# A change to a kernel

A Trainium2 kernel in raw Bass. Each change is traced through the code before it is run; then its result is given, and at the end why.

## The inputs

From the reference program:

~~~python
D_MODEL = 1024
BATCH = 1
SEQ = 512
DEPTH = 2
N_MEM = 256
NORM_EPS = 1e-6
NEG_INF = -1e30
ATTN_BLOCK = 128
LRU_WIDTH = 1024
LRU_BLOCKS = 16
LRU_BLOCK_DIM = LRU_WIDTH // LRU_BLOCKS
CONV_WIDTH = 4
LRU_C = 8.0
LRU_A_MIN = 0.9
LRU_A_MAX = 0.999
DIL_GROUPS = ((128, 1), (512, 4), (2048, 16))
DIL_HEADS = 4
DIL_HEAD_DIM = 128
DIL_WIDTH = DIL_HEADS * DIL_HEAD_DIM
DIL_QKV = len(DIL_GROUPS) * DIL_WIDTH
MEM_HEADS = 4
MEM_HEAD_DIM = 64
MEM_WIDTH = MEM_HEADS * MEM_HEAD_DIM
NSA_HEADS = 16
NSA_KV_GROUPS = 2
NSA_HEADS_PER_GROUP = NSA_HEADS // NSA_KV_GROUPS
NSA_HEAD_DIM = 64
NSA_WIDTH = NSA_HEADS * NSA_HEAD_DIM
NSA_KV = NSA_KV_GROUPS * NSA_HEAD_DIM
CMP_BLOCK = 32
CMP_STRIDE = 16
SLC_BLOCK = 64
SLC_TOP_N = 8
WIN_SIZE = 512
PHI_HIDDEN = 256
SEL_FORCE = 1e6
N_EVEN = (DEPTH + 1) // 2
N_ODD = DEPTH // 2
HAWK_IN_SPLITS = (LRU_WIDTH, LRU_WIDTH, DIL_QKV, DIL_QKV, DIL_QKV, DIL_WIDTH, MEM_WIDTH, MEM_WIDTH)
HAWK_IN = sum(HAWK_IN_SPLITS)
MEM_LEN = 256
def setup_inputs(seed=0):
    out = dict(first_inputs(seed))
    for name, value in second_inputs(seed + 1).items():
        if name != "x":
            out[name + "_2"] = value
    return out
def setup_inputs(seed=0):
    import zlib
    import numpy as np
    out = dict(_drawn_inputs(seed))
    spreads = {}
    factors = {'hawk_norm': 5.693,
     'hawk_gate_a_b': 8.0,
     'hawk_gate_x_b': 8.0,
     'hawk_mem_norm': 8.0,
     'nsa_norm': 7.273,
     'nsa_pe_k': 8.0,
     'nsa_pe_v': 2.949,
     'nsa_mem_norm': 8.0,
     'mem_2': 3.609,
     'lambda_q1_2': 4.649,
     'lambda_k1_2': 4.924,
     'lambda_q2_2': 8.0,
     'lambda_k2_2': 6.804,
     'diff_subln_g_2': 38.924,
     'w_mem_kv_2': 3.529,
     'w_br_mem_2': 3.528,
     'router_bias_2': 6.895}
    for name, (base, spread) in spreads.items():
        noise = np.random.default_rng([zlib.crc32(name.encode()), seed]).standard_normal(out[name].shape)
        drawn = base * np.exp(spread * noise) if base else spread * noise
        out[name] = __import__('jax').numpy.asarray(drawn.astype(out[name].dtype))
    for name, factor in factors.items():
        out[name] = (out[name] * factor).astype(out[name].dtype)
    return out
~~~

## The kernel

This version passes the check below. Parts that the changes do not touch are left out, as marked.

~~~python
import itertools
from collections import namedtuple
from contextlib import ExitStack, contextmanager
import concourse.bass as bass
import numpy as np
from concourse import mybir
F32 = mybir.dt.float32
F32R = mybir.dt.float32r
I32 = mybir.dt.int32
ALU = mybir.AluOpType
ACT = mybir.ActivationFunctionType
AX_X = mybir.AxisListType.X
P = 128
BANK = 512
SEQ = 512
TT = SEQ // P
D = 1024
DK = D // P
N_MEM = 256
MT = N_MEM // P
# ... lines 21 to 26 left out
DIL_GROUPS, DIL_HEADS, DIL_HD = 3, 4, 128
# ... lines 28 to 30 left out
NSA_COLS = dict(q=0, kc=1024, vc=1152, ks=1280, vs=1408, kw=1536, vw=1664, gates=1792, z=1840, qm=2864, zm=3120)
NSA_HEADS, NSA_GROUPS, NSA_HD = 16, 2, 64
CMP_BLOCK, CMP_STRIDE = 32, 16
# ... lines 34 to 40 left out
N_EXPERTS, N_EGROUPS, PER_GROUP, D_FF = 16, 4, 4, 512
MAX_OVER = 7
# ... lines 43 to 50 left out
def bag(**values):
    return namedtuple("Names", list(values))(**values)
class Chip:
    late = None
    ps = ident = columns = w_slots = col = fetched = n_fetched = early = n_early = expert_fetched = router_loaded = mem_inv = None
@contextmanager
def stage(nc, *names):
    sems, every, number = {}, [], next(stages)
    for name in names:
        base, _, n = name.partition("*")
        made = [nc.alloc_semaphore(f"{base}_{number}_{i}") for i in range(int(n or 1))]
        every += made
        sems[base] = made if n else made[0]
    with nc.Block() as block:
        yield block, bag(**sems)
    if every:
        nc.clear_and_free_semaphores(every)
    nc.all_engine_barrier()
@contextmanager
def Tensors(nc):
    with ExitStack() as stack:
        def make(name, shape, dtype=F32):
            size = 4 * int(np.prod(shape[1:]))
            gap = (LINE_AT - (nc.sbuf_base + 31) // 32 * 32) % LINE if size >= LINE // 2 else 0
            if gap:
                stack.enter_context(nc.sbuf_tensor(f"gap_{next(tensors_made)}", [P, gap // 4], F32))
            t = stack.enter_context(nc.sbuf_tensor(f"{name}_{next(tensors_made)}", shape, dtype))
            places[t.name] = (nc, nc.sbuf_base - 4 * int(np.prod(shape[1:])))
            return t
        yield make
# ... lines 81 to 84 left out
def pairs(eng, n, first=0):
# ... lines 86 to 103 left out
    return bag(hi=sb(f"{name}_hi", [P, k, n]), lo=sb(f"{name}_lo", [P, k, n]))
# ... lines 105 to 108 left out
def idle_products(pe, m, n, bank=7):
# ... lines 110 to 125 left out
    return bag(hi=hi, lo=lo, ks=ks, product=product, y=y, free=free, at=at, begun=begun, loaded=16 * len(spans), loads=loads(lo, 0, ks),
               second=loads(weight_part(m, 1)[1], *second))
def load_head(sp, s, head):
    for i, dst, src in head.loads:
# ... lines 130 to 134 left out
        if rows is None or n in rows:
# ... lines 136 to 140 left out
        if rows is None or n in rows:
# ... lines 142 to 147 left out
    for i, dst, src in head.second:
# ... lines 149 to 177 left out
    ps = m.ps
    Chunk = namedtuple("Chunk", "job c per tile low turn wn read")
    plan, tiles, lows, turns, weighted, read = [], 0, 0, 0, 0, 0
# ... lines 181 to 207 left out
        at = (first_bank(n) + j) * BANK
# ... lines 209 to 212 left out
        bank = (first_bank(n) + j) * BANK
        kind, col, w, first_col, toks_of = job["kind"], j * P, job["width"], 0, [j]
# ... lines 215 to 217 left out
        for at, t in enumerate(toks_of if kind == "N" else [0]):
# ... lines 219 to 423 left out
        return bag(product=lambda pe, j: products(pe, left, j, 1), take=lambda act, j: job["take"](act, bank_of(left, j), c, j),
                   at=leave)
def take_T(dst, func=ACT.Copy, first=0, per=4, scale=1.0):
    return lambda act, bank, c, j: act.activation(dst[:, per * c + (first + j), :], bank, func, scale=scale)
def take_N(dst, func=ACT.Copy, width=512):
# ... lines 429 to 444 left out
    return bag(g=sb("norm_gain", [P, D]), b=sb("norm_shift", [P, D]), scratch=sb("norm_rows", [P, TT, D]), dump=sb("norm_squares", [P, 2, D]),
               sums=sb("sums", [P, TT, 2]), opened=sb("opened", [P, 1]),
               **{n: sb(n, [P, TT]) for n in ("minus_mean", "squares", "var", "root", "inv")})
# ... lines 448 to 488 left out
def output_product(nc, m, yT, w, x, head, y_hi, rescale=1.0, rider=None, norm=None, rms=None):
    K = len(yT)
# ... lines 491 to 499 left out
        before = t_.scratch[:, TT - 1, :] if norm else None
# ... lines 501 to 707 left out
def running(values):
    return [0] + list(itertools.accumulate(values))
def unit_counts(units):
    return bag(pieces=running(len(u["pieces"]) for u in units),
               chunks=running(len(u["chunks"]) for u in units),
               dve_copies=running(sum(c["by"] == "dve" for c in u["chunks"]) for u in units),
               act_copies=running(sum(c["by"] == "act" for c in u["chunks"]) for u in units),
               products=running(u.get("products") is not None for u in units),
               closed=running(u["closes"] for u in units),
               scaled=running(len(u["pieces"]) if u["scales"] else 0 for u in units),
               mixed=running(len(u["pieces"]) if u["mixes"] else 0 for u in units))
def piece(mms, at, n, col, stat=0, parts=1, ready=None):
    return bag(mms=mms, at=at, n=n, col=col, stat=stat, parts=parts, ready=ready)
def unit(kind, pieces, chunks, closes=True, scales=True, mixes=False, **more):
    return dict(more, kind=kind, pieces=pieces, chunks=chunks, closes=closes, scales=scales, mixes=mixes)
def column_attention(nc, m, units, n_sets, lag, n_buf, n_slots, mode, tables=None, finish_by="dve", minus_lam=None,
                     zero_rows=(), zeros=None, loads=(), idle=(), head=None, n_keys=2, cmp_scores=None, carry=None):
    ps = m.ps
    n_units = len(units)
    cnt = unit_counts(units)
    outs = [k for k, u in enumerate(units) if u.get("finish")]
# ... lines 729 to 731 left out
    quads = tables.get("build_quad") if tables else None
# ... lines 733 to 736 left out
        places_ = [room[b // 3][:, (b % 3) * width:(b % 3 + 1) * width] for b in range(min(6, n_buf + n_keys))]
# ... lines 738 to 740 left out
        ntop, total, wt = (sb(x, [P, n_slots, 16 if quads else TT]) for x in ("minus_top", "total", "weight"))
        cmp_keys = sb("cmp_by_key", [P, 2, SEQ]) if quads else None
        cmp_rows = sb("cmp_rows", [P, len(cmp_scores), SEQ]) if cmp_scores else None
# ... lines 744 to 746 left out
        def e(k, p):
            return e_of[k % n_buf][:, p.col:p.col + p.n]
# ... lines 749 to 794 left out
            def scores(k):
                if k >= n_sets:
                    ready = s.scanned if units[k - n_sets]["kind"] != "plain" else s.exp_done
                    pe.wait_ge(ready, cnt.pieces[k - n_sets + 1])
                if units[k]["kind"] == "cmp":
                    q = units[k]["quad"]
                    pe.wait_ge(s.cmp_copied, q + 1)
                    for t in range(TT):
                        mm = pe.transpose(ps[:, t * P:(t + 1) * P], cmp_rows[:, q, t * P:(t + 1) * P], m.ident[:, :])
                    mm.then_inc(s.scores_ready, 1)
                    return
                for p in units[k]["pieces"]:
                    for out, mms in p.mms:
                        for i, (left, right) in enumerate(mms):
                            mm = pe.matmul(out, left, right, start=i == 0, stop=i == len(mms) - 1)
                    mm.then_inc(s.scores_ready, 1)
# ... lines 811 to 870 left out
            def link(ins):
                nonlocal count
                count += 1
                ins.then_inc(s.step, 1)
                dve.wait_ge(s.step, count)
# ... lines 876 to 935 left out
                        dve.tensor_tensor(w_, w_, u["gate"], ALU.mult).then_inc(s.weighed, 1)
# ... lines 937 to 948 left out
                        dve.tensor_copy(key_place(k, c), ps[:, c["at"]:c["at"] + c["n"]]).then_inc(s.copied_dve, 1)
# ... lines 950 to 1020 left out
            def build(head):
                if head >= tables.get("n_rows", 2):
                    pool.wait_ge(s.scanned, tables["free"](head, cnt))
                tables["build"](pool, head).then_inc(s.tabled, 1)
            def build_quad(q):
                if q >= 2:
                    pool.wait_ge(s.scanned, tables["free_quad"](q, cnt))
                quads(pool, q).then_inc(s.quad_tabled, 1)
# ... lines 1029 to 1064 left out
def causal_chunks(base, first="dve", second="dve", third="act"):
# ... lines 1066 to 1081 left out
    units = []
# ... lines 1083 to 1094 left out
def gated_by(yT, first=0):
# ... lines 1096 to 1111 left out
    units = []
    for h in range(MEM_HEADS):
        base = base_of(h)
        def products(even_keys, odd_keys, cmp_keys, n=h // 2):
# ... lines 1116 to 1129 left out
def lru_rider(sb, m, a, xa, yT, steps):
    K = LRU // P
# ... lines 1132 to 1134 left out
    blocks = [sb("blocks_a", [P, K, P]), sb("blocks_x", [P, K, P])]
# ... lines 1136 to 1191 left out
        return dict(kind="G", chunks=1, width=BANK, parts=range(4), ready=ready, product=product, before=before, take=take)
# ... lines 1193 to 1244 left out
        def job(name, chunks, width, kind, take, skip=0):
# ... lines 1246 to 1290 left out
    return bag(head=next_head, rows=places[xT.hi.name][1], mem_rows=places[xT.lo.name][1] + 4 * D)
# ... lines 1292 to 1297 left out
    placed, at = [], 0
# ... lines 1299 to 1305 left out
def normed_columns(nc, m, x, gain, xT, mem, mem_gain, memT, rows, pieces, blank=(), start=None):
# ... lines 1307 to 1411 left out
def nsa_columns(nc, m, rows, xT, mem_rows, memT, head, blank):
    gain, mem_gain = m.col["nsa_norm"], m.col["nsa_mem_norm"]
    with stage(nc, "turned", "taken", "split") as (block, s):
# ... lines 1415 to 1436 left out
        def _(act):
            for k in range(2 * DK):
                act.wait_ge(s.turned, full(k))
                to, g = (xT, gain) if k < DK else (memT, mem_gain)
                act.activation(as_r(to.hi[:, k % DK, :]), place(k), ACT.Copy, scale=g[:, k % DK:k % DK + 1]).then_inc(s.taken, 1)
        @block.vector
        def _(dve):
            for k in range(2 * DK):
                dve.wait_ge(s.taken, full(k))
                to, g = (xT, gain) if k < DK else (memT, mem_gain)
# ... lines 1447 to 1453 left out
NEAR_COL = (0, 128, 384, 640)
NEAR_ORDER = ((1, 2), (2, 2), (3, 4), (0, 4))
def near_chunks(base):
    return [dict(by="dve", at=base, n=512, dst=0,
                 turns=[(NEAR_COL[0], base), (NEAR_COL[1], base + P), (NEAR_COL[1] + P, base + 2 * P), (NEAR_COL[2], base + 3 * P)]),
            dict(by="act", at=base + 512, n=384, dst=512,
                 turns=[(NEAR_COL[2] + P, base + 512), (NEAR_COL[3], base + 512 + P), (NEAR_COL[3] + P, base + 512 + 2 * P)])]
def plain_scores(out, q, k):
    return [(out, [(q, k)])]
def dilated(nc, m, a, qT, kT, v, yT, spare, head, carry):
    slopes = alibi_slopes(DIL_GROUPS * DIL_HEADS)
    with Tensors(nc) as sb:
        at = (0, 256, 256 + SEQ, 256 + 2 * SEQ)
# ... lines 1467 to 1469 left out
        def build(pool, h):
            for g in range(DIL_GROUPS):
                ins = pool.tensor_scalar(rows[h % 2][g], dist[g], -slopes[4 * g + h], 1.0, ALU.mult, ALU.mult)
            return ins
        units = []
# ... lines 1475 to 1508 left out
def compress(nc, m, a, kc, vc, k_cmp, v_cmp, gates, tables):
# ... lines 1510 to 1513 left out
    with Tensors(nc) as sb, stage(nc, "w1_loaded*8", "w2_loaded", "tables_loaded", "zeroed", "embedded", "sums_ready", "sums_taken", "turned",
# ... lines 1515 to 1537 left out
        def _(pe):
# ... lines 1539 to 1546 left out
            for i in range(2):
                for k in range(n_pos):
                    if k % 4 == 0:
                        pe.wait_ge(s.w1_loaded[4 * i + k // 4], 16)
                    blocks = flat(src[i][:, :, :])[:, 2 * k:2 * k + CMP_STRIDE * (rows - 1) + 1:CMP_STRIDE]
# ... lines 1552 to 1599 left out
        def _(act):
            for i in range(2):
                act.wait_ge(s.sums_ready, i + 1)
                act.activation(sums[0:rows, i, :], m.ps[0:rows, (2 + i) * BANK:(2 + i) * BANK + PHI], ACT.Copy).then_inc(s.sums_taken, 1)
            for n in range(4):
                act.wait_ge(s.offset, n + 1)
                blocks = m.ps[:, (4 + n) * BANK:(4 + n) * BANK + NSA_GROUPS * per_group].rearrange("p (g n) -> p g n", n=per_group)
# ... lines 1607 to 1613 left out
def stack_halves(dst, per, scale=1.0):
# ... lines 1615 to 1625 left out
    return bag(hi=hi, low=low)
# ... lines 1627 to 1633 left out
    return bag(hi=hi, low=low)
def twice_halves(dst, per=1):
# ... lines 1636 to 1648 left out
    return bag(hi=hi, low=low)
def take_values(vs, vw, gates):
    def take(act, bank, c, j):
        for n, dst in enumerate((vs, vw)):
# ... lines 1653 to 1659 left out
def nsa_layer(nc, m, a, x, moe, ready):
# ... lines 1661 to 1663 left out
    with Tensors(nc) as sb:
        yT = sb("nsa_yT", [P, NSA_OUT // P, SEQ])
        with Tensors(nc) as sb1:
# ... lines 1667 to 1671 left out
            gates = sb1("gates", [P, TT, 3 * NSA_HEADS])
            qms, kms, vm = memory_rooms(m)
            with Tensors(nc) as sb2:
                xT = columns_pair(sb2, "nsa_xT", DK, SEQ)
                memT = columns_pair(sb2, "memT", DK, N_MEM)
                keys = dict(job("kc", 1, 512, "M", None), spans=[(0, NSA_COLS["kc"], 3 * P), (3 * P, NSA_COLS["kw"], P)])
# ... lines 1678 to 1696 left out
            v_cmp = sb1("v_cmp", [P, NSA_GROUPS, 2, P])
            tables = bag(causal=sb1("causal", [P, SEQ]), cmp_tab=sb1("cmp_tab", [P, TT, 32]), zeros=sb1("zeros", [P, D]))
            compress(nc, m, a, kc, vc, k_cmp, v_cmp, gates, tables)
            y = [yT[:, k, :] for k in range(NSA_OUT // P)]
# ... lines 1701 to 1707 stand in the diff
            next_head = head_start(m, a["w_in_2"][0], IN2["cb"], hi, lo, 4, None, (4, 4))
            output_product(nc, m, y, a["nsa_w_out"][0], x, head, y_hi, rider=tables_rider(sb1, m, a),
                           rms=bag(head=next_head, gain=tables.zeros[:, :], gain_row=a["final_norm"].rearrange("(a n) -> a n", a=1),
# ... lines 1711 to 1715 left out
PAIR_FREE = {0: 1, 3: 2, 1: 4, 2: 6, 4: 8}
MEM_SCANS = ((0, 0, 0), (1, 0, 1536), (0, 2, 512), (1, 2, 2048))
MEM_FREE = {0: 1, 3: 2, 1: 3, 4: 4}
def pair_chunks():
    def turns(c, tiles, base):
        return [(c, CAUSAL_COL[t] + j * P, CAUSAL_KEYS[j] - base + (t - j) * P) for j in tiles for t in range(j, TT)]
    return [bag(bank=5, by="act", turns=turns(0, (0,), 0), copies=[(0, 0, 0, 512)]),
            bag(bank=6, by="dve", turns=turns(1, (0,), 0), copies=[(1, 0, 0, 512)]),
            bag(bank=5, by="act", turns=turns(0, (1, 3), 512), copies=[(0, 512, 0, 512)]),
            bag(bank=6, by="dve", turns=turns(1, (1, 3), 512), copies=[(1, 512, 0, 512)]),
            bag(bank=6, by="dve", turns=turns(0, (2,), 1024) + turns(1, (2,), 768), copies=[(0, 1024, 0, 256), (1, 1024, 256, 256)])]
def mem_chunks():
    return [bag(bank=5 + c, by="dve" if c else "act", turns=[(c, t * N_MEM + j * P, t * P) for t in range(TT)], copies=[(c, j * 512, 0, 512)])
            for j in range(MT) for c in range(2)]
def nsa_units():
    units = []
# ... lines 1732 to 1739 stand in the diff
                                 free={b: ("scanned", n) for b, n in PAIR_FREE.items()}))
    return units
def nsa_attention(nc, m, a, qs, ks, kw, k_cmp, vs, vw, v_cmp, gates, yT, moe, tables, memory, head, cmp_rows):
    causal, cmp_tab, zeros = tables
    qms, kms, vm = memory
    ps, units, width = m.ps, nsa_units(), 1280
    n_units = len(units)
# ... lines 1747 to 1765 stand in the diff
            return e(i, c)[:, CAUSAL_COL[t]:CAUSAL_COL[t] + (t + 1) * P]
        def e_mem(i, c, t, n=1):
# ... lines 1768 to 1782 stand in the diff
                sp.dma_start(dram.rearrange("(b p) d -> p b d", p=P),
                             zeros[:, :].unsqueeze(1).broadcast_to([P, MAX_BLOCKS, D])).then_inc(s.cleared, 16)
            sp.wait_ge(s.scored, marks[unit_at["pair", 3, 1] + 1])
            load_head(sp, s, head)
            sp.wait_ge(s.turned, all_chunks[n_units - 2])
# ... lines 1788 to 1790 left out
        def _(pe):
            last_use = {}
            def bank_free(bank):
                if bank in last_use:
# ... lines 1795 to 1800 stand in the diff
                        pair = 2 * q + i // 2
                        mm = pe.matmul(ps[32 * i:32 * i + 32, (4 + q) * BANK:(5 + q) * BANK], k_cmp[:, q // 2, i % 2, :],
                                       as_r(qs[:, 2 * pair + part, :]).bitcast(F32), start=part == 0, stop=part == 1)
                mm.then_inc(s.cmp_made, 1)
            def pair_scores(i):
                u = units[i]
                k, g = (kw if u.branch else ks), u.quad // 2
                for n, pair in enumerate(DIFF_PAIRS):
# ... lines 1809 to 1811 left out
                    if n == 3:
                        pe.wait_ge(s.scored, marks[i] + 4)
                    for step in range(3):
                        for c, t, at in pair:
# ... lines 1816 to 1819 left out
                            if step == 2:
                                mm.then_inc(s.scored, 1)
            def mem_scores(i):
                for c, t0, at in MEM_SCANS:
                    h = 2 * units[i].pair + c
                    bank_free(at // BANK)
                    for t in (t0, t0 + 1):
                        for part in range(2):
                            to = at + (t - t0) * N_MEM
# ... lines 1829 to 1842 stand in the diff
                u = units[i]
                for n in which:
                    if n >= len(u.chunks):
                        return
                    chunk = u.chunks[n]
                    pe.wait_ge(s.scaled, sides[i] + max(c for c, _, _ in chunk.turns) + 1)
                    before = [c.by for c in u.chunks[:n]]
                    if chunk.bank == 5:
                        pe.wait_ge(s.copied_act, by_act[i] + before.count("act"))
                    elif by_dve[i] + before.count("dve"):
                        pe.wait_ge(s.copied_dve, by_dve[i] + before.count("dve"))
                    for c, col, at in chunk.turns:
                        mm = pe.transpose(ps[:, chunk.bank * BANK + at:chunk.bank * BANK + at + P], e(i, c)[:, col:col + P], m.ident[:, :])
                    mm.then_inc(s.turned, 1)
            def out(half, col, n):
# ... lines 1858 to 1865 stand in the diff
                    if outs[i] and u.branch == (u.kind == "mem"):
                        pe.wait_ge(s.out_taken, outs[i])
                halves = [slice(64 * c, 64 * c + 64) for c in range(2)]
                if u.kind == "mem":
                    for c in range(2):
                        mm = pe.matmul(out(halves[c], 0, SEQ), vm[:, part, u.pair, 128 * c:128 * c + 64], keys[i % 2][c][:, part * 512:(part + 1) * 512],
                                       start=part == 0, stop=part == 1)
                    if part:
                        mm.then_inc(s.multiplied, 1)
# ... lines 1875 to 1881 stand in the diff
                        mm = pe.matmul(out(halves[c], j * P, n), v[:, j, g, 64:128], keys[i % 2][c][:, CAUSAL_KEYS[j]:CAUSAL_KEYS[j] + n], start=False,
                                       stop=u.branch == 1 and j == 2)
                if part:
                    mm.then_inc(s.multiplied, 1)
            def head_row(n):
                pe.wait_ge(s.head_split, head.ks + n + 1)
# ... lines 1888 to 1904 stand in the diff
                    product(i - 3, 0)
                if 2 <= i < n_units + 2:
# ... lines 1907 to 1909 left out
                if 2 <= i < n_units + 2:
                    turn(i - 2, (4,))
                if i == n_units + 1:
                    head_row(1)
        @block.vector
        def _(dve):
            count = 0
            def link(ins):
                nonlocal count
                count += 1
                ins.then_inc(s.step, 1)
                dve.wait_ge(s.step, count)
            def scan(i, which):
                u = units[i]
                if u.kind == "pair":
                    if which[0] == 0:
                        dve.wait_ge(s.tabled, 2 * u.pair + 2)
                    for n in which:
                        c, t, at, ready = PAIR_SCANS[n]
                        dve.wait_ge(s.scored, marks[i] + ready)
                        dve.tensor_tensor_reduce(e_piece(i, c, t), ps[:, at:at + (t + 1) * P], rows[:, (2 * u.pair + c) % 4, SEQ - (t + 1) * P:SEQ],
                                                 -1.0, 3.0e38, ALU.add, ALU.min, stat(ntop, i, c, t)).then_inc(s.scanned, 1)
                elif u.kind == "mem":
                    for n in which:
                        if n < 4:
                            c, t, at = MEM_SCANS[n]
# ... lines 1936 to 1970 stand in the diff
            def finish(i):
# ... lines 1972 to 1979 stand in the diff
                if i < n_units:
                    scan(i, (0, 1))
                if i >= 4:
# ... lines 1983 to 1988 stand in the diff
                    scan(i, (2, 3, 4, 5))
                if 2 <= i < n_units + 2:
                    copy(i - 2, 1)
                if i < n_units:
# ... lines 1993 to 1998 stand in the diff
            def exponent(i, which):
                u = units[i]
                for n in which:
                    if u.kind == "pair":
                        c, t, at, ready = PAIR_SCANS[n]
                        act.wait_ge(s.scanned, marks[i] + n + 1)
                        act.activation(e_piece(i, c, t), e_piece(i, c, t), ACT.Exp, bias=stat(ntop, i, c, t), scale=-1.0,
                                       accum_out=stat(total, i, c, t)).then_inc(s.exped, 1)
                    elif u.kind == "mem" and n < 4:
# ... lines 2008 to 2010 left out
                        act.wait_ge(s.scanned, marks[i] + n + 1)
                        for t in (t0, t0 + 1):
# ... lines 2013 to 2039 stand in the diff
                    exponent(i, (2, 3, 4, 5))
                if i >= 2:
                    copy(i - 2, 1)
                if i < n_units:
# ... lines 2044 to 2047 left out
                if rows_now and rows_now[0] < len(head.y):
                    act.wait_ge(s.out_taken, outs[unit_at["pair", rows_now[-1], 1] + 1])
                elif rows_now:
                    act.wait_ge(s.scored, marks[unit_at["pair", 5, 1] + 1])
                round_head(act, s, head, rows_now)
        @block.gpsimd
        def _(pool):
            def build(h):
                if h >= 4:
# ... lines 2057 to 2084 stand in the diff
    c2 = float(np.float32(np.round((2 * np.pi - c1) * 2 ** 21) / 2 ** 21))
    c3 = float(np.float32(2 * np.pi - c1 - c2))
    memT, minus_lam = m.late.memT, m.late.minus_lam
# ... lines 2088 to 2091 left out
    turns = sb("turns", [P, SEQ])
# ... lines 2093 to 2126 left out
    def act(eng, s):
        for k in range(DK):
            eng.wait_ge(s.mem_turned, k + 1)
            eng.activation(as_r(memT.hi[:, k, :]), m.ps[:, bank_of(k):bank_of(k) + N_MEM], ACT.Copy).then_inc(s.mem_taken, 1)
        eng.wait_ge(s.dots_ready, 2)
        eng.activation(flat(ex[:, :, :]), flat(dots[:, :, :]), ACT.Exp).then_inc(s.dots_exped, 1)
# ... lines 2133 to 2137 left out
    def link(dve, s, ins):
        counts["step"] += 1
        ins.then_inc(s.table_step, 1)
        dve.wait_ge(s.table_step, counts["step"])
    def lambdas(dve, s):
# ... lines 2143 to 2145 left out
        dve.tensor_reduce(dots[:, :, :], prod[:, :, :, :], AX_X, ALU.add).then_inc(s.dots_ready, 1)
# ... lines 2147 to 2174 left out
    return bag(names=("mem_loaded", "tables_loaded", "mem_turned", "mem_taken", "mem_split", "dots_ready", "dots_exped", "table_step",
                      "reduced"),
               sync=sync, sync_tables=sync_tables, act=act, pe={0: turn(range(4)), 1: turn(range(4, DK)), 2: banks_free},
               dve={1: mem_low(range(4)), 2: mem_low(range(4, DK)), 3: both(lambdas, angle(sin, 0.0)),
                    4: both(angle(cos, 0.25), finish_lambdas)})
DIFF_PAIRS = (((0, 3, 0), (1, 3, 1536)), ((0, 2, 512), (1, 1, 1280)), ((0, 0, 896), (1, 2, 2048)), ((0, 1, 1024), (1, 0, 2432)))
DIFF_SCANS = ((0, 3, 0), (1, 3, 1536), (0, 2, 512), (1, 1, 1280), (0, 0, 896), (0, 1, 1024), (1, 2, 2048), (1, 0, 2432))
DIFF_KEYS = ((0, (0,), 5, 512), (512, (1, 3), 6, 512), (1024, (2,), 5, 256))
def diff_attention(nc, m, q, k, v, minus_lam, mask, head, carry):
    ps, room, width = m.ps, [flat(w[:, :, :]) for w in m.w_slots], 1280
    by_dve = (1, 3, 7)
    with Tensors(nc) as sb, stage(nc, "scored", "scanned", "exped", "weighed", "scaled", "mixed", "turned", "copied", "multiplied", "out_taken",
                                  "step", "carried", "carry_taken", *HEAD_SIGNALS) as (block, s):
        places_ = [room[n // 3][:, n % 3 * width:(n % 3 + 1) * width] for n in range(6)]
        first, second, keys = places_[0:2] + [places_[5]], (places_[2], sb("more_scores", [P, width])[:, :]), (places_[4], places_[3])
        ntop, total, wt = (sb(n, [P, 2, 2, TT]) for n in ("minus_top", "total", "weight"))
        def e(c, h, t):
            place = second[h % 2] if c else first[h % 3]
            return place[:, CAUSAL_COL[t]:CAUSAL_COL[t] + (t + 1) * P]
        def key_place(h, n):
            to, tiles, bank, cols = DIFF_KEYS[n]
# ... lines 2196 to 2199 left out
        def _(sp):
            for (i, dst, src), heads in zip(head.loads, (2, 4)):
                sp.wait_ge(s.scored, 8 * heads)
# ... lines 2203 to 2206 left out
        def _(pe):
            def scores(h, pair):
                if pair == 3:
                    pe.wait_ge(s.scored, 8 * h + 4)
                for n in range(3):
                    for c, t, at in DIFF_PAIRS[pair]:
                        rows, toks, cols = slice(64 * c, 64 * c + 64), slice(t * P, (t + 1) * P), slice(0, (t + 1) * P)
                        left, right = ((q.lo, k.hi), (q.hi, k.lo), (q.hi, k.hi))[n]
                        mm = pe.matmul(ps[:, at:at + (t + 1) * P], as_r(left[rows, h, toks]), as_r(right[rows, h, cols]), start=n == 0, stop=n == 2)
                        if n == 2:
                            mm.then_inc(s.scored, 1)
# ... lines 2218 to 2223 left out
            def turn(h, n):
# ... lines 2225 to 2229 left out
                to, tiles, bank, cols = DIFF_KEYS[n]
# ... lines 2231 to 2376 left out
def gated_conv(dve, step, cb, cc, cu, z, weights, yT):
    K = CONV2 // P
# ... lines 2379 to 2397 left out
def merge_branches(nc, m, xT, w_gates, branches, norm, mergedT, head, next_head, begun):
    steps = [(n, b) for n in range(2) for b in range(3)]
    pieces = []
    for q, (n, b) in enumerate(steps):
        pieces += [(q, True, 0, False), (q, True, 4, True)]
        K = branches[b].tiles
# ... lines 2404 to 2410 left out
        y_hi = [sb("branch_hi", [P, b.tiles, SEQ]) for b in branches]
# ... lines 2412 to 2603 left out
    gm, gsel, hit, first, second, inside = (sb(n, [P, TT, 4]) for n in (
        "group_top", "group_sel", "hit", "first", "second", "inside"))
# ... lines 2606 to 2613 left out
    by_block = sb("by_block", [P, MAX_OVER, N_EXPERTS])
# ... lines 2615 to 2663 left out
        def link(ins):
            nonlocal count
            count += 1
            ins.then_inc(s.step, 1)
            dve.wait_ge(s.step, count)
# ... lines 2669 to 2755 left out
GATE, UP, DOWN = (0, 1), (2, 3), (4, 5)
KEPT = N_EXPERTS - 2
# ... lines 2758 to 3428 left out
~~~

## The check

Each version is built for the chip and then run in the instruction-level simulator with its race detector on. The run must end, and the outputs must be finite and agree with the reference within bounds. A version can fail by a data race, a semaphore race, a deadlock, NaN or inf, wrong values, a read of memory that it has not written, or a refusal by the build. The simulator fills memory that was never written with NaN and refuses most reads of bytes that still belong to an earlier tile.

## Change 1, to the kernel above

~~~diff
--- before.py
+++ after.py
@@ -1701,7 +1701,7 @@
             y_hi = [qs[:, k, :] for k in (0, 1, 2, 3, 7, 11, 12, 13, 14, 15)]
             hi, lo, (first, second) = qs[:, 8:11, :], qs[:, 4:7, :], pieces_of(NSA_OUT // P)[0:2]
             head = head_start(m, a["nsa_w_out"][0], 0, hi, lo, first[1], token_products(m, hi, lo, y, y_hi), second,
-                              y=[(y[k], y_hi[k]) for k in range(first[1])], at=(17, 17, 17, 20, 21, 22), begun=2)
+                              y=[(y[k], y_hi[k]) for k in range(first[1])], at=(11, 12, 13, 15, 16, 17), begun=2)
             nsa_attention(nc, m, a, qs, ks, kw, k_cmp, vs, vw, v_cmp, gates, yT, moe, tables,
                           (qms, kms, vm), head, kvc[:, :, :, :].rearrange("p a g n -> p (a g n)")[:, 0:NSA_HEADS // 4 * SEQ].rearrange("p (q n) -> p q n", n=SEQ))
             hi, lo = weight_part(m, 0)
@@ -1732,8 +1732,6 @@
     for q in range(NSA_HEADS // 4):
         if q in (1, 2):
             units.append(bag(kind="mem", quad=q, pair=q - 1, branch=1, marks=4, sides=2, chunks=mem_chunks(), free={b: ("exped", n) for b, n in MEM_FREE.items()}))
-        units.append(bag(kind="cmp", quad=q, pair=0, branch=0, marks=1, sides=1, free={0: ("scanned", 1)}, chunks=[
-            bag(bank=5, by="act", turns=[(0, t * P, t * P) for t in range(TT)], copies=[(None, 0, 0, 512)])]))
         for pair in (2 * q, 2 * q + 1):
             for branch in range(2):
                 units.append(bag(kind="pair", quad=q, pair=pair, branch=branch, marks=8, sides=2, chunks=pair_chunks(),
@@ -1747,19 +1745,21 @@
     room = [flat(w[:, :, :]) for w in m.w_slots]
     marks, sides, all_chunks = (running(f(u) for u in units) for f in (lambda u: u.marks, lambda u: u.sides, lambda u: len(u.chunks)))
     by_act, by_dve = (running(sum(c.by == by for c in u.chunks) for u in units) for by in ("act", "dve"))
-    made = running(u.kind != "cmp" for u in units)
-    outs = running(u.kind != "cmp" and u.branch == 1 for u in units)
-    unit_at = {(u.kind, u.quad if u.kind == "cmp" else u.pair, u.branch): i for i, u in enumerate(units)}
+    outs = running(u.branch == 1 for u in units)
+    unit_at = {(u.kind, u.pair, u.branch): i for i, u in enumerate(units)}
+    n_quads, first_use = NSA_HEADS // 4, {0: 1, 3: 2, 1: 3, 2: 4, 4: 4}
+    quad_bank = (0, 3, 1, 2)
     slopes = alibi_slopes(NSA_HEADS)
-    with Tensors(nc) as sb, stage(nc, "cmp_made", "cmp_copied", "scored", "scanned", "exped", "weighed", "scaled", "turned", "copied_act", "copied_dve",
+    with Tensors(nc) as sb, stage(nc, "cmp_made", "cmp_copied", "cmp_scored", "cmp_scanned", "cmp_shifted", "cmp_exped", "cmp_weighed", "cmp_scaled",
+                                  "cmp_turned", "cmp_taken_act", "cmp_taken_dve", "scored", "scanned", "exped", "weighed", "scaled", "turned", "copied_act", "copied_dve",
                                   "multiplied", "out_taken", "step", "tabled", "quad_tabled", "cleared", *HEAD_SIGNALS) as (block, s):
         rows = sb("table_rows", [P, 4, SEQ])
-        quads = sb("table_quads", [P, 2, TT, 4, 32])
-        cmp_keys = sb("cmp_by_key", [P, 2, SEQ])
+        quads = sb("table_quads", [P, n_quads, TT, 4, 32])
         places_ = [room[n // 3][:, n % 3 * width:(n % 3 + 1) * width] for n in range(6)]
         e_places = (places_[0:2], places_[4:6], places_[2:4])
         keys = [[sb("by_key", [P, width])[:, :] for _ in range(2)] for _ in range(2)]
-        ntop, total, wt = (sb(n, [P, 2, 16]) for n in ("minus_top", "total", "weight"))
+        ntop, total, wt = (sb(n, [P, 2, 2 * TT]) for n in ("minus_top", "total", "weight"))
+        cmp_top, cmp_total, cmp_wt = (sb(n, [P, n_quads, 16]) for n in ("cmp_minus_top", "cmp_total", "cmp_weight"))
         def e(i, c):
             return e_places[i % 3][c]
         def e_piece(i, c, t):
@@ -1768,15 +1768,19 @@
             return e(i, c)[:, t * N_MEM:(t + n) * N_MEM]
         def stat(tensor, i, c, t, n=1):
             return tensor[:, i % 2, c * TT + t:c * TT + t + n]
-        def blocks(i):
-            return e(i, 0)[:, 0:SEQ].rearrange("p (a n) -> p a n", n=32)
+        def blocks(q):
+            return cmp_rows[:, q, :].rearrange("p (a n) -> p a n", n=32)
+        def by_block(stats, q):
+            return stats[:, q, :].unsqueeze(2).broadcast_to([P, 16, 32])
+        def quad_scores(q):
+            return ps[:, quad_bank[q] * BANK:(quad_bank[q] + 1) * BANK]
+        def quad_turned(q):
+            return ps[:, (5 + q % 2) * BANK:(6 + q % 2) * BANK]
         def chunk_copies(i, chunk):
-            u = units[i]
             for c, to, at, n in chunk.copies:
-                dst = cmp_keys[:, u.quad % 2, :] if c is None else keys[i % 2][c][:, to:to + n]
-                yield dst, ps[:, chunk.bank * BANK + at:chunk.bank * BANK + at + n]
+                yield keys[i % 2][c][:, to:to + n], ps[:, chunk.bank * BANK + at:chunk.bank * BANK + at + n]
         def finished(i):
-            return units[i].kind != "cmp" and units[i].branch == 1
+            return units[i].branch == 1
         @block.sync
         def _(sp):
             for dram in (moe.x_rows, moe.y_rows):
@@ -1795,6 +1799,8 @@
                     j = last_use[bank]
                     kind, n = units[j].free[bank]
                     pe.wait_ge(s.scanned if kind == "scanned" else s.exped, marks[j] + n)
+                else:
+                    pe.wait_ge(s.cmp_scanned, first_use[bank])
             def compressed(q):
                 for part in range(2):
                     for i in range(4):
@@ -1829,14 +1835,21 @@
                             mm = pe.matmul(ps[:, to:to + N_MEM], as_r(qms[:, h, t * P:(t + 1) * P]), as_r(kms[:, h, part, :]),
                                            start=part == 0, stop=part == 1)
                     mm.then_inc(s.scored, 1)
-            def cmp_scores(i):
-                bank_free(0)
-                pe.wait_ge(s.cmp_copied, units[i].quad + 1)
+            def cmp_scores(q):
+                pe.wait_ge(s.cmp_copied, q + 1)
                 for t in range(TT):
-                    mm = pe.transpose(ps[:, t * P:(t + 1) * P], cmp_rows[:, units[i].quad, t * P:(t + 1) * P], m.ident[:, :])
-                mm.then_inc(s.scored, 1)
+                    mm = pe.transpose(quad_scores(q)[:, t * P:(t + 1) * P], cmp_rows[:, q, t * P:(t + 1) * P], m.ident[:, :])
+                mm.then_inc(s.cmp_scored, 1)
+            def cmp_turn(q):
+                pe.wait_ge(s.cmp_scaled, q + 1)
+                if q >= 2:
+                    pe.wait_ge(s.copied_act, by_act[1])
+                    pe.wait_ge(s.copied_dve, by_dve[1])
+                for t in range(TT):
+                    mm = pe.transpose(quad_turned(q)[:, t * P:(t + 1) * P], cmp_rows[:, q, t * P:(t + 1) * P], m.ident[:, :])
+                mm.then_inc(s.cmp_turned, 1)
             def scores(i):
-                {"pair": pair_scores, "mem": mem_scores, "cmp": cmp_scores}[units[i].kind](i)
+                (pair_scores if units[i].kind == "pair" else mem_scores)(i)
                 for bank in units[i].free:
                     last_use[bank] = i
             def turn(i, which):
@@ -1858,8 +1871,6 @@
                 return ps[half, 7 * BANK + col:7 * BANK + col + n]
             def product(i, part):
                 u = units[i]
-                if u.kind == "cmp":
-                    return
                 if part == 0:
                     pe.wait_ge(s.copied_act, by_act[i + 1])
                     pe.wait_ge(s.copied_dve, by_dve[i + 1])
@@ -1875,7 +1886,8 @@
                     return
                 v, g = (vw if u.branch else vs), u.quad // 2
                 if part == 0 and u.branch == 0:
-                    pe.matmul(out(slice(0, P), 0, SEQ), v_cmp[:, g, u.pair % 2, :], cmp_keys[:, u.quad % 2, :], start=True, stop=False)
+                    pe.wait_ge(s.cmp_taken_dve if u.quad % 2 else s.cmp_taken_act, u.quad // 2 + 1)
+                    pe.matmul(out(slice(0, P), 0, SEQ), v_cmp[:, g, u.pair % 2, :], cmp_rows[:, u.quad, :], start=True, stop=False)
                 for j in ((0, 1), (3, 2))[part]:
                     for c in range(2):
                         n = (TT - j) * P
@@ -1888,17 +1900,22 @@
                 head.product(pe, n)
             compressed(0)
             compressed(1)
-            pe.wait_ge(s.cmp_copied, 1)
-            scores(0)
-            compressed(2)
-            compressed(3)
-            pe.wait_ge(s.cmp_copied, 4)
-            for i in range(1, n_units + 3):
+            for q in range(2, n_quads):
+                cmp_scores(q - 2)
+                compressed(q)
+            cmp_scores(2)
+            cmp_scores(3)
+            for i in range(n_units + 3):
                 if i < n_units:
                     scores(i)
                 if i == n_units:
                     pe.wait_ge(s.scanned, marks[n_units])
                     head_row(0)
+                if i in (2, 3):
+                    for q in (2 * i - 4, 2 * i - 3):
+                        cmp_turn(q)
+                    pe.wait_ge(s.cmp_taken_act, i - 1)
+                    pe.wait_ge(s.cmp_taken_dve, i - 1)
                 if 2 <= i < n_units + 2:
                     turn(i - 2, (0, 1))
                 if i >= 3:
@@ -1936,35 +1953,40 @@
                             dve.wait_ge(s.scored, marks[i] + n + 1)
                             dve.tensor_reduce(stat(ntop, i, c, t, 2), ps[:, at:at + 2 * N_MEM].rearrange("p (a n) -> p a n", a=2), AX_X,
                                               ALU.max, negate=True).then_inc(s.scanned, 1)
-                elif which[0] == 0:
-                    dve.wait_ge(s.scored, marks[i] + 1)
-                    dve.wait_ge(s.quad_tabled, u.quad + 1)
-                    link(dve.tensor_tensor(e(i, 0)[:, 0:SEQ], ps[:, 0:SEQ], quads[:, u.quad % 2, :, :, :].rearrange("p t h n -> p (t h n)"), ALU.add))
-                    link(dve.tensor_reduce(ntop[:, i % 2, :], blocks(i), AX_X, ALU.max, negate=True))
-                    dve.tensor_tensor(blocks(i), blocks(i), ntop[:, i % 2, :].unsqueeze(2).broadcast_to([P, 16, 32]), ALU.add).then_inc(s.scanned, 1)
+            def cmp_scan(q):
+                dve.wait_ge(s.cmp_scored, q + 1)
+                dve.wait_ge(s.quad_tabled, q + 1)
+                dve.tensor_tensor(cmp_rows[:, q, :], quad_scores(q), quads[:, q, :, :, :].rearrange("p t h n -> p (t h n)"), ALU.add).then_inc(s.cmp_scanned, 1)
+            def cmp_shift(q):
+                dve.wait_ge(s.cmp_scanned, q + 1)
+                link(dve.tensor_reduce(cmp_top[:, q, :], blocks(q), AX_X, ALU.max, negate=True))
+                dve.tensor_tensor(blocks(q), blocks(q), by_block(cmp_top, q), ALU.add).then_inc(s.cmp_shifted, 1)
+            def cmp_weigh(q):
+                dve.wait_ge(s.cmp_exped, q + 1)
+                link(dve.tensor_reduce(cmp_total[:, q, :], blocks(q), AX_X, ALU.add))
+                link(dve.reciprocal(cmp_wt[:, q, :], cmp_total[:, q, :]))
+                w = cmp_wt[:, q, :].rearrange("p (a n) -> p a n", a=4)
+                dve.tensor_tensor(w, w, gates[:, :, 12 * q:12 * q + 12:3], ALU.mult).then_inc(s.cmp_weighed, 1)
+            def cmp_copy(q):
+                dve.wait_ge(s.cmp_turned, q + 1)
+                dve.tensor_copy(cmp_rows[:, q, :], quad_turned(q)).then_inc(s.cmp_taken_dve, 1)
             def weigh(i):
                 u = units[i]
                 dve.wait_ge(s.exped, marks[i + 1])
-                n = 16 if u.kind == "cmp" else 2 * TT
-                tot, w = total[:, i % 2, 0:n], wt[:, i % 2, 0:n]
-                if u.kind == "cmp":
-                    link(dve.tensor_reduce(tot, blocks(i), AX_X, ALU.add))
+                tot, w = total[:, i % 2, :], wt[:, i % 2, :]
                 if u.kind == "mem":
                     dve.reciprocal(w, tot).then_inc(s.weighed, 1)
                     return
                 link(dve.reciprocal(w, tot))
-                if u.kind == "cmp":
-                    w, gate = w.rearrange("p (a n) -> p a n", a=4), gates[:, :, 12 * u.quad:12 * u.quad + 12:3]
-                else:
-                    first = 6 * u.pair + u.branch + 1
-                    w, gate = w.rearrange("p (c t) -> p t c", c=2), gates[:, :, first:first + 4:3]
+                first = 6 * u.pair + u.branch + 1
+                w, gate = w.rearrange("p (c t) -> p t c", c=2), gates[:, :, first:first + 4:3]
                 dve.tensor_tensor(w, w, gate, ALU.mult).then_inc(s.weighed, 1)
             def copy(i, nth):
                 mine = [c for c in units[i].chunks if c.by == "dve"][nth:nth + 1]
                 for chunk in mine:
                     dve.wait_ge(s.turned, all_chunks[i] + units[i].chunks.index(chunk) + 1)
                     if i >= 2:
-                        dve.wait_ge(s.multiplied, made[i - 1])
+                        dve.wait_ge(s.multiplied, i - 1)
                     for dst, src in chunk_copies(i, chunk):
                         ins = dve.tensor_copy(dst, src)
                     ins.then_inc(s.copied_dve, 1)
@@ -1972,8 +1994,12 @@
                 u = units[i]
                 if finished(i):
                     n = NSA_HEADS // 2 + u.pair if u.kind == "mem" else u.pair
-                    dve.wait_ge(s.multiplied, made[i + 1])
+                    dve.wait_ge(s.multiplied, i + 1)
                     dve.tensor_tensor(yT[:, n, :], ps[:, 7 * BANK:8 * BANK], yT[:, n, :], ALU.mult).then_inc(s.out_taken, 1)
+            for q in range(n_quads):
+                cmp_scan(q)
+                if q < 3:
+                    cmp_shift(q)
             for i in range(n_units + 4):
                 if 3 <= i < n_units:
                     dve.wait_ge(s.turned, all_chunks[i - 2])
@@ -1983,6 +2009,8 @@
                     finish(i - 4)
                 if 1 <= i <= n_units:
                     weigh(i - 1)
+                if i in (2, 3):
+                    cmp_copy(2 * i - 3)
                 if 2 <= i < n_units + 2:
                     copy(i - 2, 0)
                 if i < n_units:
@@ -1993,6 +2021,13 @@
                     scan(i, (6, 7))
                 if 2 <= i < n_units + 2:
                     copy(i - 2, 2)
+                if i == 0:
+                    cmp_shift(3)
+                    cmp_weigh(0)
+                    cmp_weigh(1)
+                if i == 1:
+                    cmp_weigh(2)
+                    cmp_weigh(3)
                 split_head(dve, s, head, [n for n, at in enumerate(head.at) if at == i])
         @block.scalar
         def _(act):
@@ -2013,27 +2048,34 @@
                             src = ps[:, at + (t - t0) * N_MEM:at + (t - t0 + 1) * N_MEM]
                             ins = act.activation(e_mem(i, c, t), src, ACT.Exp, bias=stat(ntop, i, c, t), accum_out=stat(total, i, c, t))
                         ins.then_inc(s.exped, 1)
-                    elif u.kind == "cmp" and n == 0:
-                        act.wait_ge(s.scanned, marks[i + 1])
-                        act.activation(e(i, 0)[:, 0:SEQ], e(i, 0)[:, 0:SEQ], ACT.Exp).then_inc(s.exped, 1)
+            def cmp_exponent(q):
+                act.wait_ge(s.cmp_shifted, q + 1)
+                act.activation(cmp_rows[:, q, :], cmp_rows[:, q, :], ACT.Exp).then_inc(s.cmp_exped, 1)
+            def cmp_copy(q):
+                act.wait_ge(s.cmp_turned, q + 1)
+                act.activation(cmp_rows[:, q, :], quad_turned(q), ACT.Copy).then_inc(s.cmp_taken_act, 1)
             def copy(i, nth):
                 u = units[i]
                 mine = [c for c in u.chunks if c.by == "act"][nth:nth + 1]
                 for chunk in mine:
                     act.wait_ge(s.turned, all_chunks[i] + u.chunks.index(chunk) + 1)
-                    if u.kind == "cmp" and u.quad >= 2:
-                        act.wait_ge(s.multiplied, made[unit_at["cmp", u.quad - 1, 0]])
-                    elif i >= 2:
-                        act.wait_ge(s.multiplied, made[i - 1])
+                    if i >= 2:
+                        act.wait_ge(s.multiplied, i - 1)
                     for dst, src in chunk_copies(i, chunk):
                         ins = act.activation(dst, src, ACT.Copy)
                     ins.then_inc(s.copied_act, 1)
             for q in range(NSA_HEADS // 4):
                 act.wait_ge(s.cmp_made, q + 1)
                 act.activation(cmp_rows[:, q, :], ps[:, (4 + q) * BANK:(5 + q) * BANK], ACT.Copy).then_inc(s.cmp_copied, 1)
+            for q in range(3):
+                cmp_exponent(q)
             for i in range(n_units + 2):
+                if i == 1:
+                    cmp_exponent(3)
                 if i < n_units:
                     exponent(i, (0, 1))
+                if i in (2, 3):
+                    cmp_copy(2 * i - 4)
                 if i >= 2:
                     copy(i - 2, 0)
                 if i < n_units:
@@ -2057,28 +2099,31 @@
                     pool.wait_ge(s.scanned, marks[unit_at["pair", (h - 4) // 2, 1] + 1])
                 pool.tensor_scalar(rows[:, h % 4, :], causal[:, :], -slopes[h], 1.0, ALU.mult, ALU.mult).then_inc(s.tabled, 1)
             def build_quad(q):
-                if q >= 2:
-                    pool.wait_ge(s.scanned, marks[unit_at["cmp", q - 2, 0] + 1])
                 for n in range(4):
-                    ins = pool.tensor_scalar(quads[:, q % 2, :, n, :], cmp_tab[:, :, :], -slopes[4 * q + n], 1.0, ALU.mult, ALU.mult)
+                    ins = pool.tensor_scalar(quads[:, q, :, n, :], cmp_tab[:, :, :], -slopes[4 * q + n], 1.0, ALU.mult, ALU.mult)
                 ins.then_inc(s.quad_tabled, 1)
-            build_quad(0)
-            build(0)
-            build(1)
+            def cmp_scale(q):
+                pool.wait_ge(s.cmp_weighed, q + 1)
+                pool.tensor_tensor(blocks(q), blocks(q), by_block(cmp_wt, q), ALU.mult).then_inc(s.cmp_scaled, 1)
+            for q in range(n_quads):
+                build_quad(q)
+            for h in range(4):
+                build(h)
+            cmp_scale(0)
+            cmp_scale(1)
             for i, u in enumerate(units):
                 pool.wait_ge(s.weighed, i + 1)
-                for c in range(u.sides):
-                    if u.kind == "cmp":
-                        ins = pool.tensor_tensor(blocks(i), blocks(i), wt[:, i % 2, :].unsqueeze(2).broadcast_to([P, 16, 32]), ALU.mult)
-                    for t in () if u.kind == "cmp" else (3, 2, 1, 0):
+                for c in range(2):
+                    for t in (3, 2, 1, 0):
                         place = e_piece(i, c, t) if u.kind == "pair" else e_mem(i, c, t)
                         ins = pool.tensor_scalar(place, place, stat(wt, i, c, t), 1.0, ALU.mult, ALU.mult)
                     ins.then_inc(s.scaled, 1)
-                if u.kind == "cmp" and u.quad + 1 < NSA_HEADS // 4:
-                    build_quad(u.quad + 1)
-                if u.kind == "pair" and u.branch == 0 and u.pair + 1 < NSA_HEADS // 2:
-                    build(2 * u.pair + 2)
-                    build(2 * u.pair + 3)
+                if i == 0:
+                    cmp_scale(2)
+                    cmp_scale(3)
+                if u.kind == "pair" and u.branch == 1 and u.pair + 2 < NSA_HEADS // 2:
+                    build(2 * u.pair + 4)
+                    build(2 * u.pair + 5)
 def tables_rider(sb, m, a):
     magic = 1.5 * 2.0 ** 23
     c1 = 6.28125
~~~

### Trace

1. The diff, in order.
- `head.at` moves from (17, 17, 17, 20, 21, 22) to (11, 12, 13, 15, 16, 17).
- The four "cmp" units leave `units`. `n_units`, `marks`, `all_chunks` and `unit_at` change.
- `made` is dropped. `first_use`, `quad_bank` and nine `cmp_*` semaphores are added.
- `quads` grows from 2 to 4 slots and `cmp_keys` goes. Statistics `cmp_top`, `cmp_total` and `cmp_wt` are added.
- `cmp_rows` becomes the in-place buffer for scores, exponents, weights and turned keys.
- PE: quad scores use banks 0, 3, 1, 2; turned quads use banks 5 and 6; new waits are added.
- DVE, ACT and Pool: `cmp_scan`, `cmp_shift`, `cmp_weigh`, `cmp_copy`, `cmp_exponent`, `cmp_scale`; `build` runs two pairs ahead.

2. Unit numbers. Old: cmp0=0, p0=1,2, p1=3,4, mem=5, cmp=6, p2=7,8, p3=9,10, mem=11, cmp=12, p4=13,14, p5=15,16, cmp=17, p6=18,19, p7=20,21; 22 units. New: p0=0,1, p1=2,3, mem=4, p2=5,6, p3=7,8, mem=9, p4=10,11, p5=12,13, p6=14,15, p7=16,17; 18 units.

3. Does the opening of PE respect the banks? `compressed(0)` and `(1)` fill banks 4 and 5. `cmp_scores(0)` waits `cmp_copied` 1 and fills bank 0; `compressed(2)` fills bank 6; `cmp_scores(1)` fills bank 3; `compressed(3)` fills bank 7; then banks 1 and 2. `pe.wait_ge(s.cmp_scanned, first_use[bank])` asks 1, 2, 3, 4 for banks 0, 3, 1, 2, which matches the DVE scan order. Bank 4 asks 4, and a fourth scan implies all four copies out of banks 4 to 7. The first use of each bank is covered.

4. Is `cmp_rows` overwritten while still read? `cmp_scan(q)` waits `cmp_scored` q+1, set by the last transpose, and the Trainium skill's TensorE page says matmuls complete in program order. Then `cmp_shifted`, `cmp_exped`, `cmp_weighed`, `cmp_scaled`, `cmp_turned` and `cmp_taken_*` form a chain, each wait up to `cmp_turned` at q+1. The DVE statistics pass through `link`. `cmp_copy` splits even quads to ACT and odd ones to DVE, and `product` waits the right one at `u.quad // 2 + 1`. The chain is closed.

5. Turned quads in banks 5 and 6. At i=2 quads 0 and 1 are turned, then PE waits both taken counts at 1 before `turn(0, (0, 1))`. At i=3 quads 2 and 3 wait `by_act[1]` = 2 and `by_dve[1]` = 3, unit 0's copies, then taken counts of 2. Each bank is emptied before its next writer.

6. Can the opening deadlock? DVE `cmp_shift(3)` comes after unit 0's scans, and ACT `cmp_exponent(3)` waits for it at i=1. `cmp_weigh(2)` and `(3)` follow at the end of DVE i=1. Pool's `cmp_scale(2)` and `(3)` follow unit 0, which is weighed at DVE i=1. PE at i=3 needs those scales, and unit 2's weights depend on nothing that PE issues later. DVE `cmp_copy(1)` at i=2 needs only `cmp_turn(1)`, issued after `scores(2)`, whose scanned banks belong to unit 1. No cycle appears.

7. Pool tables. `build(4)` waits unit `("pair", 0, 1)` scanned, after that unit is weighed. Pairs 0 to 5 build heads 4 to 15, so all 16 exist. `quads` has one slot per quad, so dropping its reuse wait is sound.

8. `multiplied` waits. Every unit now increments it once, so `i - 1` in `copy` and `i + 1` in `finish` mean the products of units up to i-2 and up to i. Operands are legal: Pool touches only SBUF, and `cmp_scan` has one PSUM input.

9. Head rows. At i=11, 12, 13 the y rows of pairs 0, 1, 2 are rounded. Pair 2 finishes at DVE i=10 (unit 6), and pairs 0 and 1 earlier. Weight rows at 15, 16, 17 wait scores of unit 13. `head_row(0)` at PE i=18 waits `head_split` of ks+1, reached on DVE by i=15 if ks is 3. Nothing circular.

10. Score buffers against the last weight load. `e_places = (places_[0:2], places_[4:6], places_[2:4])` is indexed by i % 3 and unchanged. The sync queue waits `s.turned` at `all_chunks[n_units - 2]`, which covers units up to n_units-3. The load after it is on unprinted lines, but `head_start` was given `second`, and its bag holds `second=loads(weight_part(m, 1)[1], *second)`, so the load goes into a weight slot. Is that slot free?

11. Old numbers: the wait covers units up to 19. Unit 19 uses 19 % 3 = 1, so `places_[4:6]` is done. Units 20 and 21 still own indices 2 and 0, places 2, 3, 0, 1. The only attention room free was places 4 and 5, which are `room[1]` floats 1280 to 3840. The wait was exactly fitted to that pair.

12. New numbers: the wait covers units up to 15, and 15 % 3 = 0 frees `places_[0:2]`. Unit 16 uses 16 % 3 = 1, so `places_[4:6]`; unit 17 uses `places_[2:4]`. The pair freed has moved while the destination has not.

13. Could the destination lie elsewhere? Three 1280-wide places share a slot. `weight_part(m, 0)` is handed to a head of 4 tiles, which suggests 2048-float halves; the second low part would then be `room[1]` from 2048 on, inside places 4 and 5. The body of `weight_part` is left out, so this is inferred. The passing kernel excludes places 0 to 3, and a wait on `turned` has a use only if the load hits attention room.

14. What orders the load against unit 16? `scan(16)` at DVE waits `all_chunks[14]`, not the load. Unit 16 is scanned, exponentiated by ACT, scaled by Pool and turned by PE at i=18. At i=17 PE issues `scores(17)` and only then the turns of unit 15 that release the load, so `scores(16)` is already out. The load therefore falls while Pool and PE use unit 16's scores. Nothing makes it wait for `all_chunks[17]`. DMA writes and engine accesses to the same bytes are unordered.

15. Space: `quads` gains 4096 bytes per partition and `cmp_keys` gives back 4096. Statistics grow by 576. This is small.

16. Weighing. The compressed path closes at every wait. The fault expected is the second head load overwriting unit 16's probabilities in places 4 and 5, because 22 units left index 1 free first and 18 units leave index 0 free first. The race detector should meet it before values are compared. The remaining doubt is the unprinted destination.

Verdict before the run: it fails with a data race (chance of passing: 12 in 100).

### Result

The version failed with a data race.

~~~text
RaceCondition: Single-core race (core 0)
WRITE(weights_3) without proper synchronization with prior op WRITE(weights_3) which is Pool instruction #271, but this WRITE is only synchronized with Pool instructions through #263. The current op is SDMA packets on HWDGE queue of SP (qSPDynamicHW) engines 0,1,2,3,4,5,6,7,8,9,10,11,12,13,14,15 (#173 on engine 0).
Prior Instruction I-8570 :  PL TensorScalarPtr out=[dt.float32@weights_3_set+2560:[[4096, 128], [1, 128]]] in=[dt.float32@weights_3_set+2560:[[4096, 128], [1, 128]], dt.float32@weight_90_set+4:[[16, 128], [1, 1]], 1] op0=AluOpType.mult reverse0=False op1=AluOpType.mult reverse1=False apply_transpose=False is_tensor_scalar_addr=False is_scalar_tensor_tensor=False is_tensor_tensor_scan=False negate_second_output=False  update:S[scaled_9_0]++1
Current Instruction I-5957 :  SP DMACopy wait:S[turned_9_0]>=78 out=[dt.float32@weights_3_set+2048:[[4096, 128], [512, 2], [1, 512]]] in=[dt.float32@in_nsa_w_out_set+393216:[[1024, 128], [131072, 2], [1, 512]]] queue=qSPDynamicHW mode=Copy oob_is_err=True cce_op=AluOpType.bypass single_packet=False ant_dge_precooked=True  update:S[first_half_0]+=16
~~~

## Trying a fix

Step 12 found it. Pool #271 scales unit 16, side 1, tile 0 at `weights_3`+2560, `places_[5]`; the SP load at +2048 waits only `turned` 78, the chunks of units 0 to 15. Index 0, freed by unit 15, must own `places_[4:6]`.

~~~diff
--- before.py
+++ after.py
@@ -1757,5 +1757,5 @@
         quads = sb("table_quads", [P, n_quads, TT, 4, 32])
         places_ = [room[n // 3][:, n % 3 * width:(n % 3 + 1) * width] for n in range(6)]
-        e_places = (places_[0:2], places_[4:6], places_[2:4])
+        e_places = (places_[4:6], places_[0:2], places_[2:4])
         keys = [[sb("by_key", [P, width])[:, :] for _ in range(2)] for _ in range(2)]
         ntop, total, wt = (sb(n, [P, 2, 2 * TT]) for n in ("minus_top", "total", "weight"))
~~~

Unit 15 becomes the last user of places 4 and 5; units 16 and 17 get places 0 to 3, so a count of 78 covers the destination shown. The rotation stays three deep, and no count or space total moves. The first use of each place shifts by a unit at most, behind the stage barrier. The remaining risk is a second fault in the tail or in a later stage, which the race could have hidden. Chance of passing: 88 in 100.

The patched version passed the check.

The run confirms that the one-line swap removes the reported race and uncovers no other fault; the patched version was not run on a chip. It cures the fault and gives up no part of the change. "must own `places_[4:6]`" is too strong: with `e_places` as it was, the sync queue could wait for `all_chunks[n_units - 1]`, or 83, instead, which would hold the load back until unit 16 is turned; that wait was not run. The lines that issue the load are left out, so the claim that 78 covers its destination rests on the one destination in the message and on the passing run.

## Why change 1 failed

The deciding rule comes from the code: a count of `turned` frees the score places of the units that it covers and of no later unit. In the passing kernel 22 units made unit 19 the last one covered, and it held `places_[4:6]`, while units 20 and 21 used places 0 to 3. A chip could be harmed too: the Trainium skill says engines synchronize only through semaphores, so the load can overwrite probabilities or be overwritten. That is not run.

The trace in hindsight. Steps 10 to 14 decided it, and they hold.

Step 13 rested on a guess at `weight_part`, whose body is left out; the message settles the destination, with columns 2048 to 3071 of a slot whose row is 4096, and with it step 16's doubt. Step 9's split of the head rows rests on the unprinted `pieces_of`; the message's source offset, 393216 or 3 × 128 rows of 1024, agrees with a first piece of three tiles. The trace named no second fault, and the patched version showed none.

To carry over. When a change alters the number of units in a loop whose buffers rotate with the unit number, here by `i % 3`, recompute which buffer each wait counted from the end, such as `all_chunks[n_units - 2]`, sets free, and compare it with the bytes that the released access, here a DMA, touches.
